# A change to a kernel

A Trainium2 kernel in raw Bass. Each change is traced through the code before it is run; then its result is given, and at the end why.

## The inputs

From the reference program:

~~~python
D_MODEL = 1024
BATCH = 1
SEQ = 512
DEPTH = 1
D_MIX = 2 * D_MODEL
D_CONV = D_MIX // 2
D_LRU = D_MIX - D_CONV
CONV_GROUPS = 8
LRU_HEADS = 8
LRU_HEAD_DIM = D_LRU // LRU_HEADS
CONV_KERNEL = 31
SHORT_CONV = 4
LRU_C = 8.0
D_IN = 3 * D_CONV + 2 * D_LRU
EPS = 1e-6
N_META = 16
GRID_W = 64
Q_BLOCK = 128
ROPE_THETA = 10000.0
MLA_HEADS = 4
Q_LORA = 256
KV_LORA = 128
NOPE_DIM = 128
ROPE_DIM = 64
V_DIM = 128
QK_DIM = NOPE_DIM + ROPE_DIM
GQA_HEADS = 4
GQA_KV_HEADS = 2
GQA_DIM = 128
AXIAL_HALF = GQA_DIM // 2
MLA_WIDTH = MLA_HEADS * V_DIM
GQA_WIDTH = GQA_HEADS * GQA_DIM
MIX_WIDTH = MLA_WIDTH + GQA_WIDTH
IN_SPLITS = (Q_LORA, KV_LORA, ROPE_DIM, GQA_HEADS * GQA_DIM, GQA_KV_HEADS * GQA_DIM, GQA_KV_HEADS * GQA_DIM)
IN_COLS = sum(IN_SPLITS)
IN_OFFSETS = tuple(int(o) for o in np.cumsum(IN_SPLITS)[:-1])
N_EXPERTS = 32
TOP_K = 4
D_FF = D_MODEL
SWIGLU_LIMIT = 7.0
SWIGLU_ALPHA = 1.702
RMS_EPS = 1e-6
LN_EPS = 1e-5
DEEPNORM_ALPHA = (2.0 * DEPTH) ** 0.25
def setup_inputs(seed=0):
    out = dict(first_inputs(seed))
    for name, value in second_inputs(seed + 1).items():
        if name != "x":
            out[name + "_2"] = value
    return out
def setup_inputs(seed=0):
    import zlib
    import numpy as np
    out = dict(_drawn_inputs(seed))
    spreads = {}
    factors = {'dw_b': 4.444,
     'cln_b': 6.888,
     'pw2_b': 3.803,
     'br': 8.0,
     'bi': 4.67,
     'g_q_a_2': 4.67,
     'g_q_gqa_2': 5.606,
     'g_k_gqa_2': 5.089,
     'b_router_2': 3.538,
     'b_gate_up_2': 8.0,
     'b_down_2': 6.41,
     'ln2_b_2': 2.853}
    for name, (base, spread) in spreads.items():
        noise = np.random.default_rng([zlib.crc32(name.encode()), seed]).standard_normal(out[name].shape)
        drawn = base * np.exp(spread * noise) if base else spread * noise
        out[name] = __import__('jax').numpy.asarray(drawn.astype(out[name].dtype))
    for name, factor in factors.items():
        out[name] = (out[name] * factor).astype(out[name].dtype)
    return out
~~~

## The kernel

This version passes the check below. Parts that the changes do not touch are left out, as marked.

~~~python
from contextlib import ExitStack
import math
import concourse.bass as bass
from concourse import mybir
F32 = mybir.dt.float32
F32R = mybir.dt.float32r
I32 = mybir.dt.int32
U32 = mybir.dt.uint32
ALU = mybir.AluOpType
ACT = mybir.ActivationFunctionType
AX = mybir.AxisListType
P = 128
D = 1024
KD = D // P
T = 512
TC = T // P
META = 16
L = T + META
LC = TC + 1
# ... lines 20 to 26 left out
HM = 4
NOPE, ROPE = 128, 64
# ... lines 29 to 76 left out
ADDED = [sum(max(x - 1, 0) for x in FIRST_TAPS[:j]) for j in range(9)]
class Steps:
    def __init__(self, eng, sem):
        self.eng, self.sem, self.n = eng, sem, 0
    def go(self, ins):
        self.n += 1
        ins.then_inc(self.sem, 1)
    def wait(self):
        self.eng.wait_ge(self.sem, self.n)
    def link(self, ins):
        self.go(ins)
        self.wait()
def program(nc, a, out, h1_dram, y_dram):
    slot_rows = nc.dram_tensor("slot_rows", (P * BLOCKS, 2), F32, kind="Internal").ap()
    slot_blocks = slot_rows.rearrange("(p b) w -> p b w", b=BLOCKS)
    with ExitStack() as ctx:
        sems = {}
        def sig(name):
            if name not in sems:
                sems[name] = ctx.enter_context(nc.semaphore(name))
            return sems[name]
        def sb(name, shape, dt=F32):
            return ctx.enter_context(nc.sbuf_tensor(name, shape, dt))
        ps = ctx.enter_context(nc.psum_tensor("ps", [P, 8, 512], F32))
# ... lines 101 to 103 left out
        qk_rows = sb("qk_rows", [P, 2 * P + E])
        small = sb("small", [P, 512])
        split = sb("split", [P, 2, SPLITS, D], F32R)
        xTs = sb("xTs", [P, 2, KD, P], F32R)
# ... lines 108 to 113 stand in the diff
        FILL_AT = ARENA - 842
        arena = sb("arena", [P, ARENA])
        slots = sb("slots", [P, 36])
        bgu = sb("bgu", [P, 2 * D], F32R)
        eo = sb("eo", [P, P], F32R)
        hTm = sb("hTm", [P, 2, KD, META], F32R)
        def ch(name, k=0, n=1):
            o = CHAN[name][0] + k
            return chan[:, o:o + n]
        def cst(name, lo=0, hi=None, p=P):
            o, n = CONST[name]
            return const[0:p, o + lo:o + (n if hi is None else hi)]
# ... lines 126 to 135 stand in the diff
                if len(shape) == 3:
                    v = v.rearrange("p (a b c) -> p a b c", b=shape[1], c=shape[2])
                return v
        m1 = Area()
# ... lines 140 to 168 left out
        flat = [x[:].rearrange("p a k n -> p (a k n)").rearrange("p (k n) -> p k n", n=T) for x in (xTs, aTs)]
        hT_hi, hT_low = halves(flat[0]) + halves(flat[1]), halves(hT_rest) + [bgu[:, q * T:(q + 1) * T] for q in range(4)]
        vc_hi = halves(Area(AT_LRU).take(KD, T, of=arena_r))
        v_tmp = Area(AT_LRU).take(KD, T)
        vc_lo = halves(Area(AT_VC).take(KD, T, of=arena_r))
        scs_lo = halves(Area(AT_V).take(KD, T, of=arena_r))
        scs_hi = hT_hi
        ylru_lo = halves(Area(AT_Y).take(KD, T, of=arena_r))
# ... lines 177 to 215 stand in the diff
        xe = m3.take(D)
        ysb = m3.take(D)
        actv = m3.take(D)
        glu = m3.take(2, T)
# ... lines 220 to 287 left out
        def rows_of(t):
            return P if t < TC else META
        BANK_QN = [4 + j for j in range(HM)]
        ONE = cst("one")
        IDENT = cst("ident")
# ... lines 293 to 303 left out
        def last_use(n):
# ... lines 305 to 314 left out
            if n == T_Q:
                return sig("qp_ps"), TC
            if n == T_KV:
                return sig("vm_ps"), LC
            return sig("w_lo"), N_SPLIT + 4 * (n - T_O + 1)
        ORDER = [TC] + list(range(TC))
        Z_UNITS = [(0, t) for t in ORDER] + [(1, t) for t in range(TC)] + [(2, t) for t in range(LC)]
        Z_WIDE = (448, 512, 512)
# ... lines 323 to 328 stand in the diff
        TURN_BANK = (0, 2, 4, 4)
        BIAS_BANK = (4, 5, 6, 2)
        loads_before = [len([n for n in range(N_PHASE1) if n % RING1 == s_]) if s_ < RING1 else 0 for s_ in range(SLOTS)]
        def both_rows(tt, e):
            ident = cst("ident")
            return tt(eo[:], ident[:, bass.ds(e, 1)].to_broadcast([P, P]), ident[:, bass.ds(e + E, 1)].to_broadcast([P, P]),
# ... lines 335 to 380 left out
        def mix_free(eng, n):
            if n == 2:
                eng.wait_ge(sig("scores_ps"), len(UNITS))
# ... lines 384 to 393 left out
        def _(sp):
# ... lines 395 to 398 left out
            def load(n, dst, src):
                if n >= RING1:
                    sp.wait_ge(*last_use(n - RING1))
                sp.dma_start(dst, src).then_inc(tile_ready[n % RING1], 16)
# ... lines 403 to 417 left out
            for n in range(N_IN2):
                g, kk = n // 2, n % 2
# ... lines 420 to 464 left out
        def _(pool):
# ... lines 466 to 491 left out
            for j in range(KD):
                for q in range(1, FIRST_TAPS[j]):
                    at = ADDED[j] + q - 1
                    pool.wait_ge(sig("tap_made"), MADE[j] + q + 1)
                    if at > 0:
                        pool.wait_ge(sig("tap_added"), at)
                    G.tensor_tensor(vc[:, j, :], vc[:, j, :], tap_out[:, at % 4, :], ALU.add).then_inc(sig("tap_added"), 1)
            pool.wait_ge(sig("slots_stored"), 16)
            pool.wait_ge(sig("u_taken"), N_IN)
            pool.dma_start(gate1[:], a["rows"][:, ROWS["gate_b"]:ROWS["gate_b"] + D].partition_broadcast(P)).then_inc(sig("gateb_in"), 16)
            pool.dma_start(x2[:], a["x"].rearrange("(t p) d -> p t d", p=P)).then_inc(sig("xtok_in"), 16)
            pool.wait_ge(sig("pw2_ready"), 2 * N_PW2)
            pool.dma_start(rows1.rearrange("p a b -> p (a b)"),
                           a["rows"][:, ROWS["final_g"]:ROWS["final_g"] + 3 * D].partition_broadcast(P)).then_inc(sig("rows1_in"), 16)
            pool.dma_start(h[0:META, TC, :], a["meta_tokens_2"][:, :]).then_inc(sig("meta_in"), 16)
            def load_rows(dst, name, n, signal):
                pool.dma_start(dst, a["rows"][:, ROWS[name]:ROWS[name] + n].partition_broadcast(P)).then_inc(signal, 16)
            pool.wait_ge(sig("h_ready"), LC)
            pool.dma_start(tab[:, 0:TC, :], a["tab"][0:T, :].rearrange("(t p) n -> p t n", p=P)).then_inc(sig("tab_in"), 16)
            pool.dma_start(tab[0:META, TC, :], a["tab"][T:L, :]).then_inc(sig("tab_in"), 16)
# ... lines 512 to 588 left out
            with pool.Fori(1, n_items) as m:
                def load_slots(dst, item, signal):
                    b = pool.value_load(bint[0:1, bass.ds(item, 1)], min_val=0, max_val=BLOCKS - 1)
                    pool.dma_start(dst.rearrange("p (o w) -> p o w", o=1), slot_blocks[:, bass.ds(b, 1), :]).then_inc(signal, 16)
# ... lines 593 to 608 left out
        def _(pe):
            mm = nc.tensor.matmul
# ... lines 611 to 630 left out
            def attention(pe):
                mm = nc.tensor.matmul
                def scores(u):
                    hh, qt = UNITS[u]
                    b = 2 * (u % 2)
                    q = slice(qt * P, (qt + 1) * P)
# ... lines 637 to 651 stand in the diff
                        pe.wait_ge(sig("probT"), 2 * u)
                    pe.wait_ge(sig("prob"), u + 1)
                    for c in range(TC):
                        i = nc.tensor.transpose(ps[:, 4, c * P:(c + 1) * P], pr[:, u % 2, c * P:(c + 1) * P], IDENT)
                    i = nc.tensor.transpose(ps[0:META, 5, 0:P], pr[:, u % 2, T:L], IDENT)
                    i.then_inc(sig("probT_ps"), 1)
                def weigh(u):
                    hh, qt = UNITS[u]
                    pe.wait_ge(sig("probT"), 2 * (u + 1))
                    if u >= 2:
                        pe.wait_ge(sig("o_taken"), u - 1)
                    for c in range(LC):
                        r = rows_of(c)
                        if hh < HM:
                            val = vm[0:r, c, hh * P:(hh + 1) * P]
                        else:
# ... lines 668 to 684 stand in the diff
                    i = nc.tensor.transpose(ps[:, TURN_BANK[t] + k // 4, (k % 4) * P:(k % 4 + 1) * P], o_tok[:, t, k * P:(k + 1) * P], IDENT)
                i.then_inc(sig("oT_ps"), 1)
            def item_index(one, bank):
                for c in range(TC):
                    i = mm(ps[:, bank, 0:2], one[:, c, :], dcur[:, c, :], start=(c == 0), stop=(c == TC - 1))
# ... lines 690 to 694 left out
            def experts(pe):
# ... lines 696 to 740 left out
                with pe.Fori(0, n_items) as i:
# ... lines 742 to 746 left out
                    def pair(p, banks, lhs, k, start, stop):
                        for n_ in range(2):
# ... lines 749 to 751 left out
                            product(c, banks, lhs, k + n_, 1, 0, False, False).then_inc(sig("hi_used"), 1)
# ... lines 753 to 800 left out
            for kk in range(KD):
                pe.wait_ge(sig("xsq"), kk + 1)
                mm(ps[:, 4, :], cst("mean"), rep[:, kk % 2, :], start=(kk == 0), stop=(kk == KD - 1)).then_inc(sig("xsq_summed"), 1)
# ... lines 804 to 824 left out
            for n in range(N_IN):
                if n >= 2:
                    pe.wait_ge(sig("u_taken"), n - 1)
                dst = [ps[:, 2 * (n % 2) + half, :] for half in range(2)]
# ... lines 829 to 899 left out
            def turn_h(i):
# ... lines 901 to 909 left out
                for k in range(KD):
                    dst = ps[:, b, k * META:(k + 1) * META] if t == TC else ps[:, b + k // 4, (k % 4) * P:(k % 4 + 1) * P]
# ... lines 912 to 914 left out
            def z_half(unit, kk):
# ... lines 916 to 925 left out
                for q in range(4):
                    k = 4 * kk + q
                    for x_, w_ in THREE:
                        i = mm(ps[0:r, Z_BANK[unit], 0:wd], hz[t][:, x_, k, :], w[w_][:, q, :],
                               start=(k == 0 and (x_, w_) == (0, 0)), stop=(k == KD - 1 and (x_, w_) == (0, 1)))
                if kk == 1:
                    i.then_inc(sig("z_ready"), 1)
                elif unit + 1 == LC:
                    i.then_inc(sig("z_used"), 1)
            def turn_a(o):
                t = ORDER[o]
                r = rows_of(t)
                pe.wait_ge(sig("rotated"), AT_A + o + 1)
                if o >= 1:
                    pe.wait_ge(sig("turned"), o)
# ... lines 941 to 954 stand in the diff
            turn_h(0)
            turn_h(1)
            z_half(0, 0)
# ... lines 958 to 986 left out
            pe.wait_ge(sig("turned"), LC)
            for j in range(HM):
                pe.wait_ge(sig("z"), LC + TC + j + 1)
# ... lines 990 to 996 stand in the diff
                           wq[:, k, :].rearrange("p (h n) -> p h n", h=HM)[:, :, P:192], start=(k == 0), stop=(k == 1))
                i.then_inc(sig("qp_ps"), 1)
            wait_tile(pe, T_KV)
            wkv = tile(T_KV)[:, 0:D]
            pe.wait_ge(sig("z"), 2 * LC + TC)
# ... lines 1002 to 1032 stand in the diff
            def mixed(n, t):
                if n < 2 or t == 0:
                    pe.wait_ge(sig("w_lo"), N_SPLIT + 4 * (n + 1))
                pe.wait_ge(sig("oT_lo"), 2 * (t + 1))
                half, g = n % 2, n // 2
                w = [x.rearrange("p (k n) -> p k n", k=4) for x in mix_parts(n)]
                for kk in range(4):
# ... lines 1040 to 1085 left out
        def _(act):
# ... lines 1087 to 1132 left out
            def weights_high(s):
# ... lines 1134 to 1138 left out
                A(split_parts(s)[0][:, c_], tile(ring_tile(s))[:, c_], ACT.Copy).then_inc(sig("w_hi"), 1)
# ... lines 1140 to 1147 left out
            for k in range(KD):
                act.wait_ge(sig("hT"), k + 1)
                A(hT_hi[k], hT[:, k, :], ACT.Copy).then_inc(sig("hT_hi"), 1)
            weights_high(-N_INR)
            weights_high(-N_INR + 1)
            for n in range(18):
# ... lines 1154 to 1158 left out
                if n < KD:
                    for q in range(FIRST_TAPS[n]):
# ... lines 1161 to 1164 left out
                        else:
                            at = ADDED[n] + q - 1
                            if at >= 4:
                                act.wait_ge(sig("tap_added"), at - 3)
                            A(tap_out[:, at % 4, :], src, ACT.Copy, scale=w).then_inc(sig("tap_made"), 1)
# ... lines 1170 to 1189 left out
            for k in range(KD):
                act.wait_ge(sig("v_pass"), 2 * KD + k + 1)
                A(vc_hi[k], vc[:, k, :], ACT.Copy).then_inc(sig("v_act"), 1)
            gate_sig(N_IN - 1)
            weights_high(1)
            for n in range(N_PW2):
                for m in (2 * n, 2 * n + 1):
# ... lines 1197 to 1199 left out
                    A(scs_hi[m], scs[:, m, :], ACT.Copy).then_inc(sig("parts_hi"), 1)
                weights_high(n + 2)
            split_done(act, N_PW2 - 1)
            for k in range(4):
                A(ylru_hi[k], ylru[:, k, :], ACT.Copy).then_inc(sig("parts_hi"), 1)
# ... lines 1205 to 1217 left out
            def h_out(i):
                t = ORDER[i]
                for q in range(2):
                    act.wait_ge(sig("hT2_ps"), max(2 * i + q + 1, 2))
                    A(hz[t][:, 0, 4 * q:4 * q + 4, :], turned_h(i, q), ACT.Copy).then_inc(sig("hT2"), 1)
            def z_out(unit):
# ... lines 1224 to 1227 left out
                A(z[0:r, t, :], ps[0:r, Z_BANK[unit], 0:wd], ACT.Copy).then_inc(sig("z"), 1)
# ... lines 1229 to 1234 left out
            def a_out(o):
                t = ORDER[o]
                r = rows_of(t)
                tk = slice(t * P, t * P + r)
# ... lines 1239 to 1243 left out
                A(krT[:, tk], ps[:, 0, 3 * P:3 * P + r], ACT.Copy).then_inc(sig("turned"), 1)
            def b_out(t):
                act.wait_ge(sig("turned_ps"), AT_B + t + 1)
                A(qgT[:, :, t * P:(t + 1) * P], ps[:, 1, :].rearrange("p (h n) -> p h n", h=4), ACT.Copy).then_inc(sig("turned"), 1)
            def c_out(t):
                r = rows_of(t)
                act.wait_ge(sig("turned_ps"), AT_C + t + 1)
                A(kgT[:, :, t * P:t * P + r], ps[:, 2 + t % 2, 0:256].rearrange("p (h n) -> p h n", h=2)[:, :, 0:r], ACT.Copy).then_inc(sig("turned"), 1)
            nc.scalar.preload_act_table_set("natural_log_exp_and_others")
            W_Z = N_PW2 + N_OUT
# ... lines 1254 to 1307 left out
            for j in range(HM):
                act.wait_ge(sig("qkn_ps"), j + 1)
                A(qnT[:, j, :], ps[:, BANK_QN[j], :], ACT.Copy).then_inc(sig("qkn"), 1)
            def values_out(t):
                r = rows_of(t)
                act.wait_ge(sig("vm_ps"), t + 1)
                A(vm[0:r, t, :], ps[0:r, BANK_QN[t] if t < TC else 2, :], ACT.Copy).then_inc(sig("vm"), 1)
            for t in range(LC):
                c_out(t)
                if t < HM:
                    act.wait_ge(sig("qkn_ps"), HM + t + 1)
                    A(knT[:, t, 0:T], ps[:, BANK_QN[t], :], ACT.Copy).then_inc(sig("qkn"), 1)
                if t >= 1:
                    values_out(t - 1)
            act.wait_ge(sig("qkn_ps"), 2 * HM + 1)
            A(knT[:, :, T:L], ps[:, 3, 0:HM * META].rearrange("p (h n) -> p h n", h=HM), ACT.Copy).then_inc(sig("qkn"), 1)
# ... lines 1324 to 1330 stand in the diff
                act.wait_ge(sig("nmax"), u + 1)
                if u >= 2:
                    act.wait_ge(sig("probT_ps"), u - 1)
                A(pr[:, u % 2, :].rearrange("p (a b) -> p a b", a=2), ps[:, 2 * (u % 2):2 * (u % 2) + 2, 0:HALF], ACT.Exp,
                  bias=nmaxs[:, u:u + 1], scale=scale, accum_out=psums[:, u:u + 1]).then_inc(sig("prob"), 1)
            def turned(u):
# ... lines 1337 to 1339 left out
                A(pT[:, u % 2, 0:T], ps[:, 4, :], ACT.Copy).then_inc(sig("probT"), 1)
                A(pT[0:META, u % 2, T:LC * P], ps[0:META, 5, 0:P], ACT.Copy).then_inc(sig("probT"), 1)
            def mix_high(i):
                n, kk = i // 4, i % 4
# ... lines 1344 to 1348 left out
                dst = mix_parts(n)[0]
                A(dst[:, kk * 512:(kk + 1) * 512], tile(T_O + n)[:, kk * 512:(kk + 1) * 512], ACT.Copy,
                  scale=ch("g_o", 4 * (n // 2) + kk)).then_inc(sig("w_hi"), 1)
# ... lines 1352 to 1358 left out
            def oT_high(t):
                act.wait_ge(sig("oT_ps"), t + 1)
                for q in range(2):
                    A(oT[t][:, 0, 4 * q:4 * q + 4, :], ps[:, TURN_BANK[t] + q, :].rearrange("p (k n) -> p k n", k=4), ACT.Copy).then_inc(sig("oT"), 1)
            def h1_rstd(t):
                act.wait_ge(sig("ln_var"), t + 1)
                st.link(A(ln_ln[:, t:t + 1], bn_mv[:, t, 1:2], ACT.Ln, bias=cst("eps5")))
                A(ln_rstd[:, t:t + 1], ln_ln[:, t:t + 1], ACT.Exp, scale=-0.5).then_inc(sig("ln_rstd"), 1)
            def h1_out(t):
                act.wait_ge(sig("h1T_ps"), t + 1)
                for q in range(2):
                    A(h1T[:, t % 2, 4 * q:4 * q + 4, :], ps[:, OUT_BANK[t] + q, :].rearrange("p (k n) -> p k n", k=4), ACT.Copy).then_inc(sig("h1T"), 1)
# ... lines 1371 to 1390 left out
            A(bgu[:], bgu_raw, ACT.Copy).then_inc(sig("bgu_hi"), 1)
            act.wait_ge(sig("bias_in"), 48)
            A(bdown, bdown_raw, ACT.Copy).then_inc(sig("bgu_hi"), 1)
            h1_rstd(0)
# ... lines 1395 to 1403 stand in the diff
            for t in range(TC - 1):
                gate_exp(t)
            h1_out(3)
# ... lines 1407 to 1410 left out
            A(gT, ps[:, 5, :], ACT.Copy).then_inc(sig("gT"), 1)
            def high(x, q, bank, signal):
                A(x[:, 0, 4 * q:4 * q + 4, :], ps[:, bank, :].rearrange("p (k n) -> p k n", k=4), ACT.Copy).then_inc(signal, 1)
# ... lines 1414 to 1418 left out
            def output(n):
# ... lines 1420 to 1422 left out
                A(ysb, ps[:, 4:6, :].rearrange("p a b -> p (a b)"), ACT.Copy, scale=gate_s[:]).then_inc(sig("y_ready"), 1)
            with act.Fori(0, n_items) as i:
                def split_high(lo, hi):
                    for c in range(lo, hi):
# ... lines 1427 to 1432 left out
                        A(split[:, 0, c % SPLITS, :], chunk(c), ACT.Copy).then_inc(sig("hi_ready"), 1)
# ... lines 1434 to 1465 left out
        def _(dve):
# ... lines 1467 to 1501 left out
            def one_tap(j, bank):
# ... lines 1503 to 1508 left out
                dst = ps[:, 4 + j % 4, :] if in_bank[j] else vc[:, j, :]
# ... lines 1510 to 1534 left out
            def weights_low(s):
                dve.wait_ge(sig("w_hi"), split_count(s))
                split_free(dve, s)
                c_ = slice(0, split_wide(s))
                hi, lo = split_parts(s)
                V.tensor_tensor(lo[:, c_], tile(ring_tile(s))[:, c_], hi[:, c_], ALU.subtract).then_inc(sig("w_lo"), 1)
            def lru_vec(j):
                r, ig, s, al = (lru[:, q, :] for q in range(4))
                dve.wait_ge(sig("logs"), j + 1)
                V.tensor_tensor(r, r, s, ALU.subtract).then_inc(sig("logd"), 1)
# ... lines 1545 to 1554 left out
            for k in range(KD):
                dve.wait_ge(sig("hT_hi"), k + 1)
                V.tensor_tensor(hT_low[k], hT[:, k, :], hT_hi[k], ALU.subtract).then_inc(sig("hT_low"), 1)
# ... lines 1558 to 1562 left out
            for n in range(N_IN):
# ... lines 1564 to 1572 left out
                elif n < 16:
# ... lines 1574 to 1578 left out
                    x_ = xs[:, j % 2, :]
                    at = 0
                    for q in range(1, STAPS):
                        if q >= 2:
                            conv_taps(1)
                            dve.wait_ge(sig("dve_step"), at)
                        i = V.scalar_tensor_tensor(x_, lxb[:, j % 2, q:q + T], ch("sc_w", j * STAPS + q), x_, ALU.mult, ALU.add)
                        if q < STAPS - 1:
                            st.go(i)
                            at = st.n
# ... lines 1589 to 1594 left out
                else:
# ... lines 1596 to 1602 left out
                    if n == 19:
                        dve.wait_ge(sig("mod_cols"), 2)
                        for k in range(KD):
                            V.tensor_tensor(vc[:, k, :], vc[:, k, :], ps[:, 4, :], ALU.subtract).then_inc(sig("v_pass"), 1)
# ... lines 1607 to 1614 left out
                        for k in range(KD):
                            dve.wait_ge(sig("v_act"), 2 * KD + k + 1)
                            V.tensor_tensor(vc_lo[k], vc[:, k, :], vc_hi[k], ALU.subtract).then_inc(sig("v_pass"), 1)
# ... lines 1618 to 1624 left out
            for k in range(4, KD):
                dve.wait_ge(sig("parts_hi"), k - 3)
                V.tensor_tensor(ylru_lo[k], ylru[:, k, :], ylru_hi[k], ALU.subtract).then_inc(sig("parts"), 1)
# ... lines 1628 to 1632 left out
            for n in range(N_PW2):
# ... lines 1634 to 1636 left out
                for m in (2 * n, 2 * n + 1):
                    dve.wait_ge(sig("parts_hi"), 4 + m + 1)
                    V.tensor_tensor(scs_lo[m], scs[:, m, :], scs_hi[m], ALU.subtract).then_inc(sig("parts"), 1)
                weights_low(n + 2)
            for k in range(4):
                dve.wait_ge(sig("parts_hi"), 4 + KD + k + 1)
                V.tensor_tensor(ylru_lo[k], ylru[:, k, :], ylru_hi[k], ALU.subtract).then_inc(sig("parts"), 1)
# ... lines 1644 to 1678 left out
            def norm_apply(i):
                t = ORDER[i]
                r = rows_of(t)
                st.link(V.scalar_tensor_tensor(h[0:r, t, :], h[0:r, t, :], bn_mv[0:r, t, 0:1], rows1[0:r, 1, :], ALU.subtract, ALU.mult))
                dve.wait_ge(sig("emb_rstd"), i + 1)
                V.scalar_tensor_tensor(h[0:r, t, :], h[0:r, t, :], emb_rstd[0:r, t:t + 1], rows1[0:r, 2, :], ALU.mult, ALU.add).then_inc(sig("h_ready"), 1)
            def h_low(i):
                t = ORDER[i]
                for q in range(2):
                    dve.wait_ge(sig("hT2"), max(2 * i + q + 1, 2))
# ... lines 1689 to 1695 stand in the diff
            weights_low(W_Z)
            norm_stats(0)
            norm_apply(1)
# ... lines 1699 to 1701 left out
            weights_low(W_Z + 1)
# ... lines 1703 to 1709 left out
            def z_sums(unit):
                g, t = Z_UNITS[unit]
                r = rows_of(t)
                z, n_, at = ((zA, 3, 0), (zB, 4, 3), (zC, 2, 7))[g]
# ... lines 1714 to 1725 left out
            rope = rtmp[:, 0, :]
            rope2 = rtmp[:, 1, :]
            def rotate(dst1, dst2, x1, x2_, cos, sin, t1, t2, signal=None):
                st.go(V.tensor_tensor(t1, x1, cos, ALU.mult))
                st.link(V.tensor_tensor(t2, x2_, sin, ALU.mult))
                st.link(V.tensor_tensor(dst1, t1, t2, ALU.subtract))
                st.go(V.tensor_tensor(t1, x1, sin, ALU.mult))
                st.link(V.tensor_tensor(t2, x2_, cos, ALU.mult))
                i = V.tensor_tensor(dst2, t1, t2, ALU.add)
                if signal is None:
                    st.link(i)
                else:
                    i.then_inc(signal, 1)
            def rotate_a(o):
# ... lines 1740 to 1747 left out
                c1, s1 = tab[0:r, t, 0:32], tab[0:r, t, 32:64]
                kr = kr_two[o % 2][0:r, :]
                x1, x2_ = zA[0:r, t, 384:416], zA[0:r, t, 416:448]
                rotate(kr[:, 0:32], kr[:, 32:64], x1, x2_, c1, s1, rope[0:r, 0:32], rope2[0:r, 0:32])
                V.tensor_copy(kr[:, 64:128], kr[:, 0:64]).then_inc(sig("rotated"), 1)
            def rotate_heads(unit):
                g, t = Z_UNITS[unit]
                r = rows_of(t)
                z, n_, at, col0, first, two = ((zB, 4, 0, 0, AT_B, 2), (zC, 2, 4, P, AT_C, 4))[g - 1]
                dve.wait_ge(sig("z_rstd"), unit + 1)
                dve.wait_ge(sig("turned_ps"), first + max(t + 1 - two, 0))
# ... lines 1759 to 1764 left out
                t1 = rope[0:r, 0:n_ * 64].rearrange("p (h a n) -> p h a n", h=n_, a=2)
                t2 = rope2[0:r, 0:n_ * 64].rearrange("p (h a n) -> p h a n", h=n_, a=2)
# ... lines 1767 to 1773 left out
            weights_low(W_Z + 2)
            z_sums(3)
            weights_low(W_Z + 3)
            z_sums(4)
# ... lines 1778 to 1786 stand in the diff
            def rotate_c(t):
# ... lines 1788 to 1817 stand in the diff
                dve.wait_ge(sig("scores_ps"), u + 1)
                st.link(V.tensor_reduce(nmaxs[:, u:u + 1], ps[:, 2 * (u % 2):2 * (u % 2) + 2, 0:HALF], AX.XY, ALU.max))
                V.tensor_scalar(nmaxs[:, u:u + 1], nmaxs[:, u:u + 1], -scale, None, ALU.mult).then_inc(sig("nmax"), 1)
            def output(u):
                hh, qt = UNITS[u]
# ... lines 1823 to 1825 left out
                V.tensor_scalar(o_tok[:, qt, hh * P:(hh + 1) * P], ps[:, 6 + u % 2, 0:P], psums[:, u:u + 1], None, ALU.mult).then_inc(sig("o_taken"), 1)
            def mix_low(i):
                n, kk = i // 4, i % 4
# ... lines 1829 to 1833 left out
                V.scalar_tensor_tensor(lo[:, c_], tile(T_O + n)[:, c_], ch("g_o", 4 * (n // 2) + kk), hi[:, c_], ALU.mult, ALU.subtract).then_inc(sig("w_lo"), 1)
# ... lines 1835 to 1840 left out
            def oT_low(t):
                for q in range(2):
                    dve.wait_ge(sig("oT"), 2 * t + q + 1)
                    V.tensor_tensor(oT[t][:, 1, 4 * q:4 * q + 4, :], ps[:, TURN_BANK[t] + q, :].rearrange("p (k n) -> p k n", k=4),
                                    oT[t][:, 0, 4 * q:4 * q + 4, :], ALU.subtract).then_inc(sig("oT_lo"), 1)
# ... lines 1846 to 1865 left out
            V.tensor_tensor(bgu[E:2 * E, :], bgu_raw[E:2 * E, :], bgu[E:2 * E, :], ALU.subtract).then_inc(sig("bgu_lo"), 1)
            V.tensor_tensor(bdown[2 * E:3 * E, :], bdown_raw[2 * E:3 * E, :], bdown[2 * E:3 * E, :], ALU.subtract).then_inc(sig("bgu_lo"), 1)
# ... lines 1868 to 1907 left out
            def one_hot(dst, expert):
                V.tensor_tensor(dst, cst("iota").rearrange("p (o e) -> p o e", o=1).to_broadcast([P, TC, P]),
                                posm[:, :, expert:expert + 1].to_broadcast([P, TC, P]), ALU.is_equal).then_inc(sig("oh_ready"), 1)
            def low(x, q, bank, signal):
                V.tensor_tensor(x[:, 1, 4 * q:4 * q + 4, :], ps[:, bank, :].rearrange("p (k n) -> p k n", k=4),
                                x[:, 0, 4 * q:4 * q + 4, :], ALU.subtract).then_inc(signal, 1)
# ... lines 1914 to 2141 left out
~~~

## The check

Each version is built for the chip and then run in the instruction-level simulator with its race detector on. The run must end, and the outputs must be finite and agree with the reference within bounds. A version can fail by a data race, a semaphore race, a deadlock, NaN or inf, wrong values, a read of memory that it has not written, or a refusal by the build. The simulator fills memory that was never written with NaN and refuses most reads of bytes that still belong to an earlier tile.

## Change 1, to the kernel above

~~~diff
--- before.py
+++ after.py
@@ -108,6 +108,11 @@
         aTs = sb("aTs", [P, 2, KD, P], F32R)
         ARENA = 29760
         R_FROM, R_TO = 2048, 27552
+        with nc.sbuf_tensor("arena_k", [P, HM * L], F32R) as arena_k:
+            pass
+        with nc.sbuf_tensor("arena_to_g", [P, R_TO], F32):
+            with nc.sbuf_tensor("arena_g", [P, 2 * L], F32R) as arena_g:
+                pass
         with nc.sbuf_tensor("arena_head", [P, R_FROM], F32):
             with nc.sbuf_tensor("arena_r", [P, R_TO - R_FROM], F32R) as arena_r:
                 pass
@@ -126,10 +131,10 @@
         class Area:
             def __init__(self, at=0):
                 self.at = at
-            def take(self, *shape, of=None):
+            def take(self, *shape, of=None, base=R_FROM):
                 n = math.prod(shape)
                 assert self.at + n <= ARENA, (self.at, n)
-                v = arena[:, self.at:self.at + n] if of is None else of[:, self.at - R_FROM:self.at - R_FROM + n]
+                v = arena[:, self.at:self.at + n] if of is None else of[:, self.at - base:self.at - base + n]
                 self.at += n
                 if len(shape) == 2:
                     v = v.rearrange("p (a b) -> p a b", b=shape[1])
@@ -177,39 +182,52 @@
         ylru_hi = halves(Area(AT_VC).take(4, T, of=arena_r)) + halves(Area(AT_LXB).take(4, T, of=arena_r))
         x2 = Area(0).take(TC, D)
         m2 = Area(0)
-        qnT = m2.take(HM, T)
+        squares_at = Area(0)
+        knT_lo = m2.take(HM, L, of=arena_k, base=0)
         rtmp = m2.take(2, 384)
         tab = m2.take(LC, 192)
         assert m2.at <= KD * T
         m2 = Area(KD * T)
         qanT = m2.take(2, T)
         kvanT = m2.take(L)
-        krT = m2.take(L)
-        qpT = m2.take(2, T)
+        krT, krT_lo = m2.take(L, of=arena_r), m2.take(L, of=arena_r)
+        qp2 = m2.take(4, P, of=arena_r)
         AT_H = m2.at
         pr = Area(KD * T).take(2, L)
         wrouter = Area(AT_H - KD * E).take(KD, E)
         h = m2.take(LC, D)
+        kgT_lo = [Area(m2.at - D + g * L).take(L, of=arena_r) for g in range(2)]
+        m2.take(32)
         after_h = m2.at
         hz = [xTs, aTs, m2.take(2, KD, P, of=arena_r), m2.take(2, KD, P, of=arena_r), hTm]
-        m2.take(2 * P - P)
+        m2.take(P - 48)
         at_z = m2.at
         zA = m2.take(LC, 448)
         zB = m2.take(TC, 512)
         zC = m2.take(LC, 512)
-        knT = m2.take(HM, L)
-        qgT = m2.take(4, T)
-        kgT = m2.take(2, L)
+        knT = m2.take(HM, L, of=arena_r)
+        qgT = m2.take(4, T, of=arena_r)
+        kgT = m2.take(2, L, of=arena_g, base=R_TO)
+        heads = lambda x: x.rearrange("p (h n) -> p h n", n=P)
+        qnT, qnT_lo = [x[:].rearrange("p a k n -> p (a k n)").rearrange("p (h n) -> p h n", h=HM) for x in (xTs, aTs)]
+        qgT_lo = bgu[:].rearrange("p (h n) -> p h n", h=4)
+        zC_r = Area(at_z + 448 * LC + 512 * TC).take(LC, 512, of=arena_r)
+        rope_pair = lambda x: x.rearrange("p a (h n) -> p a h n", n=P)
+        qpT = [[(0, rope_pair(zC_r[:, 0:2, 0:256]))], [(0, rope_pair(zC_r[:, 2:4, 0:256]))], [(0, qp2.rearrange("p (a h) n -> p a h n", a=2))],
+               [(0, rope_pair(zC_r[:, 4:5, 0:256])), (2, rope_pair(Area(at_z + 3840).take(1, 256, of=arena_r)))]]
         rot = m2.take(9 * P)
         kr_two = [rot[:, 8 * P:9 * P], rot[:, 7 * P:8 * P]]
         m2 = Area(at_z)
         vm = m2.take(LC, 512)
         pT = m2.take(2, LC * P)
         junk = Area(ARENA - D).take(D)
-        o_junk = zC[:, 3:5, 0:256]
-        qrot = Area(at_z + 5 * 512).take(TC, 256)
+        o_junk = rtmp.rearrange("p a n -> p (a n)")[:, 0:512].rearrange("p (a b) -> p a b", a=2)
+        qrot = Area(at_z + 5 * 512).take(2, 512)
         o_tok = Area(after_h).take(TC, D)
         oT = [xTs, aTs, Area(2048).take(2, KD, P, of=arena_r), Area(after_h).take(2, KD, P, of=arena_r)]
+        def rope_ps(t, first, part):
+            n = 2 * part.shape[1]
+            return ps[:, BANK_QN[t], first * P:(first + n) * P].rearrange("p (a h n) -> p a h n", h=2, n=P)
         h1 = h
         h1T = Area(KD * T).take(2, KD, P)
         m3 = Area(0)
@@ -323,6 +341,11 @@
         Z_BANK = [1, 4, 5, 6, 7] + [4, 5, 6, 7] + [4, 5, 6, 7, 3]
         Z_ENDS = (LC, LC + TC, 2 * LC + TC)
         AT_A, AT_B, AT_C, AT_QP = 0, LC, LC + TC, 2 * LC + TC
+        LO_B, LO_QN = LC, LC + TC
+        LO_C, LO_KN = [LO_QN + HM + 2 * t for t in range(TC)] + [LO_QN + 3 * HM], [LO_QN + HM + 2 * t + 1 for t in range(TC)]
+        LO_QP = LO_QN + 3 * HM + 2
+        LO_END = LO_QP + TC
+        QP_DONE = [2 * HM + 1 + n for n in (1, 2, 3, 5)]
         HALF = L // 2
         UNITS = [(hh, qt) for qt in range(TC) for hh in range(8)]
         OUT_BANK = (6, 0, 2, 4)
@@ -637,15 +660,19 @@
                     if u >= 2:
                         pe.wait_ge(sig("prob"), u - 1)
                     keys = [(ps[:, b + n, 0:HALF], slice(n * HALF, (n + 1) * HALF)) for n in range(2)]
-                    for dst, kk in keys:
-                        if hh < HM:
-                            mm(dst, qnT[:, hh, q], knT[:, hh, kk], start=True, stop=False)
-                        else:
-                            i = mm(dst, qgT[:, hh - HM, q], kgT[:, (hh - HM) // 2, kk], start=True, stop=True)
-                    for dst, kk in keys:
-                        if hh < HM:
-                            pb = ROPE * (hh % 2)
-                            i = mm(dst, qpT[pb:pb + ROPE, hh // 2, q], krT[pb:pb + ROPE, kk], start=False, stop=True)
+                    if hh < HM:
+                        mine = (qnT[:, hh, q], qnT_lo[:, hh, q]), (knT[:, hh, :], knT_lo[:, hh, :])
+                    else:
+                        mine = (qgT[:, hh - HM, q], qgT_lo[:, hh - HM, q]), (kgT[:, (hh - HM) // 2, :], kgT_lo[(hh - HM) // 2])
+                    for x_, w_ in ((0, 0), (0, 1), (1, 0)):
+                        for dst, kk in keys:
+                            i = mm(dst, mine[0][x_], mine[1][w_][:, kk], start=((x_, w_) == (0, 0)), stop=(hh >= HM and x_ == 1))
+                    if hh < HM:
+                        first, part = qpT[qt][-1] if hh >= qpT[qt][-1][0] else qpT[qt][0]
+                        j = hh - first
+                        for kr in (krT, krT_lo):
+                            for dst, kk in keys:
+                                i = mm(dst, part[:, j // 2, j % 2, :], kr[:, kk], start=False, stop=(kr is krT_lo))
                     i.then_inc(sig("scores_ps"), 1)
                 def turn(u):
                     if u >= 1:
@@ -668,17 +695,18 @@
                             val = zC[0:r, c, 256 + (hh - HM) // 2 * P:256 + ((hh - HM) // 2 + 1) * P]
                         i = mm(ps[:, 6 + u % 2, 0:P], pT[0:r, u % 2, c * P:(c + 1) * P], val, start=(c == 0), stop=(c == LC - 1))
                     i.then_inc(sig("o_ps"), 1)
-                pe.wait_ge(sig("qkn"), 2 * HM + 1)
-                pe.wait_ge(sig("qpT"), TC)
+                pe.wait_ge(sig("qk_lo"), LO_END)
                 scores(0)
                 scores(1)
                 for u in range(len(UNITS)):
                     turn(u)
+                    if u >= 1:
+                        weigh(u - 1)
                     if u >= len(UNITS) - 2:
                         turn_o(u - len(UNITS) + 2)
                     if u + 2 < len(UNITS):
                         scores(u + 2)
-                    weigh(u)
+                weigh(len(UNITS) - 1)
             def turn_o(t):
                 pe.wait_ge(sig("o_norm"), 2 * (t + 1))
                 for k in range(KD):
@@ -941,14 +969,18 @@
                 for j in range(4):
                     if j < 2 and t == TC:
                         continue
+                    if j == 3 and o >= 1:
+                        pe.wait_ge(sig("qk_lo"), o)
                     src = zA[0:r, t, j * P:(j + 1) * P] if j < 3 else kr_two[o % 2][0:r, :]
                     i = nc.tensor.transpose(ps[:, 0, j * P:j * P + r], src, cst("ident", 0, r, r))
                 i.then_inc(sig("turned_ps"), 1)
             def turn_heads(t, n_, src, bank, first):
                 r = rows_of(t)
                 pe.wait_ge(sig("rotated"), first + t + 1)
-                if t >= 1:
-                    pe.wait_ge(sig("turned"), first + t)
+                if n_ == 4 and t >= 1:
+                    pe.wait_ge(sig("qk_lo"), LO_B + t)
+                if n_ == 2 and t >= 2:
+                    pe.wait_ge(sig("qk_lo"), LO_C[t - 2] + 1)
                 for j in range(n_):
                     i = nc.tensor.transpose(ps[:, bank, j * P:j * P + r], src[0:r, j * P:(j + 1) * P], cst("ident", 0, r, r))
                 i.then_inc(sig("turned_ps"), 1)
@@ -990,7 +1022,7 @@
                 for k in range(2):
                     i = mm(ps[:, BANK_QN[j], :], wq[:, k, j * 192:j * 192 + P], qanT[:, k, :], start=(k == 0), stop=(k == 1))
                 i.then_inc(sig("qkn_ps"), 1)
-            pe.wait_ge(sig("turned"), LC + TC)
+            pe.wait_ge(sig("qk_lo"), LO_B + TC)
             for t in range(TC):
                 for k in range(2):
                     i = mm(ps[:, t // 2, t % 2 * 256:(t % 2 + 1) * 256], qanT[:, k, t * P:(t + 1) * P],
@@ -1002,31 +1034,29 @@
             def values(t):
                 r = rows_of(t)
                 if t < TC:
-                    pe.wait_ge(sig("qkn"), HM + t + 1)
+                    pe.wait_ge(sig("qk_lo"), LO_KN[t] + 1)
                 else:
-                    pe.wait_ge(sig("turned"), 2 * LC + TC)
+                    pe.wait_ge(sig("qk_lo"), LO_C[TC] + 1)
                 bank = BANK_QN[t] if t < TC else 2
                 mm(ps[0:r, bank, :], kvanT[:, t * P:t * P + r],
                    wkv.rearrange("p (h n) -> p h n", h=HM)[:, :, P:256], start=True, stop=True).then_inc(sig("vm_ps"), 1)
             for t in range(LC):
                 turn_heads(t, 2, rot[:, t % 4 * 256:t % 4 * 256 + 256], 2 + t % 2, AT_C)
                 if t < HM:
-                    pe.wait_ge(sig("qkn"), t + 1)
+                    pe.wait_ge(sig("qk_lo"), LO_QN + t + 1)
                     mm(ps[:, BANK_QN[t], :], wkv[:, t * 256:t * 256 + P], kvanT[:, 0:T], start=True, stop=True).then_inc(sig("qkn_ps"), 1)
                 if t >= 1:
                     values(t - 1)
+            pe.wait_ge(sig("qk_lo"), LO_C[TC - 1] + 1)
             for j in range(HM):
                 i = mm(ps[:, 3, j * META:(j + 1) * META], wkv[:, j * 256:j * 256 + P], kvanT[:, T:L], start=True, stop=True)
             i.then_inc(sig("qkn_ps"), 1)
             values(TC)
             for t in range(TC):
                 pe.wait_ge(sig("rotated"), AT_QP + t + 1)
-                if t < 2:
-                    pe.wait_ge(sig("vm"), t + 1)
-                else:
-                    pe.wait_ge(sig("qpT"), t - 1)
-                for j in range(2):
-                    i = nc.tensor.transpose(ps[:, BANK_QN[t % 2], j * P:(j + 1) * P], qrot[:, t, j * P:(j + 1) * P], IDENT)
+                pe.wait_ge(sig("vm"), t + 1)
+                for j in range(HM):
+                    i = nc.tensor.transpose(ps[:, BANK_QN[t], j * P:(j + 1) * P], qrot[:, t % 2, j * P:(j + 1) * P], IDENT)
                 i.then_inc(sig("qpT_ps"), 1)
             pe.wait_ge(sig("vm"), LC)
             attention(pe)
@@ -1324,7 +1354,8 @@
             values_out(TC)
             for t in range(TC):
                 act.wait_ge(sig("qpT_ps"), t + 1)
-                A(qpT[:, :, t * P:(t + 1) * P], ps[:, BANK_QN[t % 2], 0:256].rearrange("p (h n) -> p h n", h=2), ACT.Copy).then_inc(sig("qpT"), 1)
+                for first, part in qpT[t]:
+                    A(part, rope_ps(t, first, part), ACT.Copy).then_inc(sig("qkn"), 1)
             def probs(u):
                 hh, qt = UNITS[u]
                 scale = (NOPE + ROPE) ** -0.5 if hh < HM else P ** -0.5
@@ -1395,9 +1426,9 @@
             h1_rstd(1)
             h1_out(0)
             h1_rstd(2)
-            h1_rstd(3)
             h1_out(1)
             h1_out(2)
+            h1_rstd(3)
             def gate_exp(t):
                 act.wait_ge(sig("best"), t + 1)
                 A(gates[:, t, :], v8[:, t, 0:TOPK], ACT.Exp, bias=nv0[:, t:t + 1], accum_out=gsum[:, t:t + 1]).then_inc(sig("gate_exp"), 1)
@@ -1689,7 +1720,7 @@
                     V.tensor_tensor(hz[t][:, 1, 4 * q:4 * q + 4, :], turned_h(i, q), hz[t][:, 0, 4 * q:4 * q + 4, :], ALU.subtract).then_inc(sig("hT_lo"), 1)
             W_Z = N_PW2 + N_OUT
             ss = z_ss.rearrange("p (t s) -> p t s", t=LC)
-            sq_two = [qnT[:, x, :] for x in range(2)]
+            sq_two = [squares_at.take(T) for x in range(2)]
             st.link(V.memset(z_ss, 1.0))
             norm_stats(TC)
             norm_apply(0)
@@ -1778,9 +1809,58 @@
             weights_low(W_Z + 4)
             dve.wait_ge(sig("tab_in"), 32)
             dve.wait_ge(sig("rows2_in"), 16)
+            def lo_of(low_, ps_, high_):
+                V.tensor_tensor(low_, ps_, high_, ALU.subtract).then_inc(sig("qk_lo"), 1)
+            def kr_low(o):
+                t = ORDER[o]
+                tk = slice(t * P, t * P + rows_of(t))
+                dve.wait_ge(sig("turned"), o + 1)
+                lo_of(krT_lo[:, tk], ps[:, 0, 3 * P:3 * P + rows_of(t)], krT[:, tk])
+            def qg_low(t):
+                dve.wait_ge(sig("turned"), AT_B + t + 1)
+                tk = slice(t * P, (t + 1) * P)
+                lo_of(qgT_lo[:, :, tk], ps[:, 1, :].rearrange("p (h n) -> p h n", h=4), qgT[:, :, tk])
+            def kg_low(t):
+                r = rows_of(t)
+                dve.wait_ge(sig("turned"), AT_C + t + 1)
+                for g in range(2):
+                    i = V.tensor_tensor(kgT_lo[g][:, t * P:t * P + r], ps[:, 2 + t % 2, g * P:g * P + r], kgT[:, g, t * P:t * P + r], ALU.subtract)
+                i.then_inc(sig("qk_lo"), 1)
+            def qn_low(j):
+                dve.wait_ge(sig("qkn"), j + 1)
+                lo_of(qnT_lo[:, j, :], ps[:, BANK_QN[j], :], qnT[:, j, :])
+            def kn_low(j):
+                dve.wait_ge(sig("qkn"), HM + j + 1)
+                lo_of(knT_lo[:, j, 0:T], ps[:, BANK_QN[j], :], knT[:, j, 0:T])
+            def qp_low(t):
+                dve.wait_ge(sig("qkn"), QP_DONE[t])
+                for first, part in qpT[t]:
+                    lower = part[ROPE:P]
+                    i = V.tensor_tensor(lower, rope_ps(t, first, part)[ROPE:P], lower, ALU.subtract)
+                i.then_inc(sig("qk_lo"), 1)
+            def rotate_qp(t):
+                dve.wait_ge(sig("qp_ps"), t + 1)
+                qv = ps[:, t // 2, t % 2 * 256:(t % 2 + 1) * 256].rearrange("p (h b n) -> p h b n", h=HM, b=2)
+                dv = qrot[:, t % 2, :].rearrange("p (h d b n) -> p h d b n", h=HM, d=2, b=2)
+                c1 = tab[:, t, 0:32].rearrange("p (o n) -> p o n", o=1).to_broadcast([P, HM, 32])
+                s1 = tab[:, t, 32:64].rearrange("p (o n) -> p o n", o=1).to_broadcast([P, HM, 32])
+                t1 = rope[:, 0:128].rearrange("p (h n) -> p h n", h=HM)
+                t2 = rope2[:, 0:128].rearrange("p (h n) -> p h n", h=HM)
+                both = lambda x: x.rearrange("p h (o n) -> p h o n", o=1).to_broadcast([P, HM, 2, 32])
+                st.go(V.tensor_tensor(t1, qv[:, :, 0, :], c1, ALU.mult))
+                st.link(V.tensor_tensor(t2, qv[:, :, 1, :], s1, ALU.mult))
+                if t >= 2:
+                    dve.wait_ge(sig("qpT_ps"), t - 1)
+                st.link(V.tensor_tensor(dv[:, :, :, 0, :], both(t1), both(t2), ALU.subtract))
+                st.go(V.tensor_tensor(t1, qv[:, :, 0, :], s1, ALU.mult))
+                st.link(V.tensor_tensor(t2, qv[:, :, 1, :], c1, ALU.mult))
+                V.tensor_tensor(dv[:, :, :, 1, :], both(t1), both(t2), ALU.add).then_inc(sig("rotated"), 1)
+                dve.wait_ge(sig("rotated"), AT_QP + t + 1)
             for i in range(LC):
                 rotate_a(i)
                 dve.wait_ge(sig("rotated"), AT_A + i + 1)
+                if i >= 2:
+                    kr_low(i - 2)
             def rotate_b(t):
                 rotate_heads(LC + t)
                 dve.wait_ge(sig("rotated"), AT_B + t + 1)
@@ -1788,30 +1868,42 @@
                 rotate_heads(LC + TC + t)
                 dve.wait_ge(sig("rotated"), AT_C + t + 1)
             z_sums(LC)
+            kr_low(3)
             z_sums(LC + 1)
+            kr_low(4)
             rotate_b(0)
             z_sums(LC + 2)
             rotate_b(1)
             z_sums(LC + 3)
+            weights_low(W_Z + 5)
+            qg_low(0)
             rotate_b(2)
-            weights_low(W_Z + 5)
+            qg_low(1)
             rotate_b(3)
+            qg_low(2)
             z_sums(LC + TC)
             z_sums(LC + TC + 1)
-            for t in range(LC):
-                rotate_c(t)
+            rotate_c(0)
+            qg_low(3)
+            for t in range(LC - 1):
+                if t >= 1:
+                    rotate_c(t)
                 if t + 2 < LC:
                     z_sums(LC + TC + t + 2)
+            for j in range(HM):
+                qn_low(j)
+            rotate_c(LC - 1)
             for t in range(TC):
-                dve.wait_ge(sig("qp_ps"), t + 1)
-                qv = ps[:, t // 2, t % 2 * 256:(t % 2 + 1) * 256].rearrange("p (h b n) -> p h b n", h=HM, b=2)
-                dv = qrot[:, t, :].rearrange("p (h b n) -> p h b n", h=HM, b=2)
-                c1 = tab[:, t, 0:32].rearrange("p (o n) -> p o n", o=1).to_broadcast([P, HM, 32])
-                s1 = tab[:, t, 32:64].rearrange("p (o n) -> p o n", o=1).to_broadcast([P, HM, 32])
-                t1 = rope[:, 0:128].rearrange("p (h n) -> p h n", h=HM)
-                t2 = rope2[:, 0:128].rearrange("p (h n) -> p h n", h=HM)
-                rotate(dv[:, :, 0, :], dv[:, :, 1, :], qv[:, :, 0, :], qv[:, :, 1, :], c1, s1, t1, t2, sig("rotated"))
-                dve.wait_ge(sig("rotated"), AT_QP + t + 1)
+                kg_low(t)
+                kn_low(t)
+                if t >= 1:
+                    rotate_qp(t - 1)
+            kg_low(TC)
+            dve.wait_ge(sig("qkn"), 2 * HM + 1)
+            lo_of(knT_lo[:, :, T:L], ps[:, 3, 0:HM * META].rearrange("p (h n) -> p h n", h=HM), knT[:, :, T:L])
+            rotate_qp(TC - 1)
+            for t in range(TC):
+                qp_low(t)
             def nmax(u):
                 hh, qt = UNITS[u]
                 scale = (NOPE + ROPE) ** -0.5 if hh < HM else P ** -0.5
~~~

### Trace

1. Hunks in diff order.
 - New views: `arena_k`, `arena_g`.
 - `take` gains `base`.
 - Arena map: `knT_lo`, `krT_lo`, `qp2`, `kgT_lo`, `qnT`/`qnT_lo` in `xTs`/`aTs`, `qgT_lo` in `bgu`, `qpT` pieces in `zC_r`, `o_junk` in `rtmp`, `qrot` with two slots.
 - Constants for `qk_lo`: `LO_*`; for `qkn`: `QP_DONE`.
 - PE: `scores` with three products (banks 0 to 3); `weigh` one unit later; waits in `turn_a` (bank 0), `turn_heads` (banks 1 to 3), `values`; qp transposes into `BANK_QN[t]`.
 - ACT: qp copies now increment `qkn`; `h1_rstd(3)` moves behind `h1_out(2)`.
 - DVE: low-part helpers, `rotate_qp`, a new order of calls.

2. Arena sums. `knT_lo` 0..2112, `rtmp` ..2880, `tab` ..3840, under 4096. From 4096: `qanT` ..5120, `kvanT` ..5648, `krT` ..6176, `krT_lo` ..6704, `qp2` ..7216, `h` ..12336, 32 more to 12368. The two `hz` tiles end at 16464, plus 80 gives `at_z` = 16544, as before (12320+4096+128). `zA` ..18784, `zB` ..20832, `zC` ..23392, `knT` ..25504, `qgT` ..27552 = `R_TO`. `kgT` ..28608, `rot` ..29760 = `ARENA`. `arena_g` holds 2*528 = 1056, exactly `kgT`; `arena_k` holds 2112. The map fits.

3. Do the reused bytes collide? `kgT_lo` is 11312..12368: `h[:, TC]` and the 32 spare. The meta row's transpose is first on PE and `kg_low` follows much later PE products. `qnT` in `xTs`/`aTs` is written after `qkn_ps`, behind all z products in PE order. `oT[0]` overwrites `xTs` only after `turn_o(0)` at u=30, issued behind `scores(31)` from u=29; the Trainium skill states that matmuls complete in program order. The `qpT` tail 20384..20640 lies after `pT` (19104..20384). These close. `o_junk` (2112..2624) lies under `oT[2]` (2048..4096); its users are left out.

4. Operand rules. The score products pair F32R views with F32R views. `qp_low` works on partitions 64..127 in both PSUM and SBUF. Rows 64..127 of the duplicated q hold the low part against the duplicated rope key, so the sum is (hi+lo)·key. Sound.

5. `qk_lo` counts by DVE order. `kr_low` 0..4 gives 5; `qg_low` 0..3 gives 9; `qn_low` 0..3 gives 13; `kg_low(0)` 14, `kn_low(0)` 15; then 16, 17, 18, 19; `kg_low(3)` 20, `kn_low(3)` 21; `kg_low(4)` 22; meta low 23; four `qp_low` reach 27. The constants: `LO_B`=5, `LO_QN`=9, `LO_C`=[13,15,17,19,21], `LO_KN`=[14,16,18,20], `LO_QP`=23, `LO_END`=27. All agree. `qkn` passes 9, then 10, 11, 12, 14: `QP_DONE` agrees.

6. Early waits. Can `turn_a` and `kr_low` block each other? `turn_a(1)` waits `qk_lo`>=1 at j=3; `kr_low(0)` runs after `rotate_a(2)` and needs only `turned`>=1. `turn_a(4)` needs 4 = `kr_low(3)`, placed after `z_sums(LC)` and needing `turned`>=4. The printed waits form no cycle, though waits in `rotate_a` are left out. There is a bank question: transposes j=0..2 of `turn_a(1)` write bank 0 while `kr_low(0)` may read columns 384 on of bank 0. The only new wait sits at j==3, so these accesses have no order. The Trainium skill's PSUM page says to guard by bank × quadrant, not by address. This is a possible bank conflict; in likely timing the three transposes finish while DVE is in `rotate_a(2)`.

7. Middle waits. The PE qp products wait `qk_lo`>=9, which `qg_low(3)` gives after `rotate_c(0)`. The k products for t=0..3 wait 10..13, given by `qn_low`. `turn_heads` for C waits 14 at t=2, 16 at t=3 and 18 at t=4; `values(0..3)` wait 15, 17, 19, 21. The meta product waits `LO_C[3]+1` = 20. Each is reached if DVE advances to `kn_low(3)`.

8. DVE in that loop, by hand:
 `for t in range(TC): kg_low(t); kn_low(t); if t >= 1: rotate_qp(t - 1)`.
 t=0: counts 14, 15. t=1: 16, 17, `rotate_qp(0)`, no slot wait. t=2: 18, 19, `rotate_qp(1)`, no slot wait. t=3: 20, 21, `rotate_qp(2)`. Inside it `if t >= 2: dve.wait_ge(sig("qpT_ps"), t - 1)` demands `qpT_ps`>=1. `qk_lo` stands at 21 here.

9. Who raises `qpT_ps`? PE does, in the loop `for t in range(TC)` that transposes `qrot`, after `values(TC)`. For t=TC, `values` takes the else branch: `pe.wait_ge(sig("qk_lo"), LO_C[TC] + 1)`, which is 22. Count 22 comes from `kg_low(TC)`, written on DVE after the whole loop, therefore behind `rotate_qp(2)`. PE waits for 22 before its first qp transpose; DVE waits for that transpose before it can give 22.

10. Could another increment break the cycle? The printed `lo_of` and final `.then_inc(sig("qk_lo"), 1)` calls are all on DVE in the order of step 5, and the constants match those counts exactly, so no spare increment exists. The qp transpose increments are the only printed ones on `qpT_ps`, and ACT merely waits on it. With two `qrot` slots the wait for t=2 is real. The old code held four slots and had no such wait. DVE's waits are in queue order, so `kg_low(4)` cannot pass it.

11. Remaining places. In attention, `weigh(u-1)` follows `turn(u)`; `turn(u)` waits on `probT` 2u, supplied by ACT's copies of the previous unit, which need no `weigh` behind `turn(u)`. The `h1_rstd(3)` move depends on left-out DVE lines.

12. Weighing. The bank 0 overlap in step 6 is possible and depends on timing. The cycle in steps 8 and 9 holds on every schedule: DVE at `qpT_ps`>=1 with `qk_lo`=21, PE at `qk_lo`>=22. The run should stop there before attention begins.

Verdict before the run: it deadlocks (chance of passing: 3 in 100).

### Result

The version failed with a data race.

~~~text
PsumBankConflict: PSUM bank conflict (core 0): DVE READ(ps) and the earlier PE WRITE(ps) both use PSUM bank 0, partitions 0-31, and nothing orders them: the earlier instruction is PE instruction #1661 and engine DVE is only synchronized with PE instructions through #1646.
Prior Instruction I-2718 :  PE Matmult out=[dt.float32@ps_set+256:[[4096, 128], [1, 128]]] in=[dt.float32@const_set:[[858, 128], [1, 128]], dt.float32@arena_set+16800:[[29760, 128], [1, 128]]] start_tensor_calc=True stop_tensor_calc=True is_transpose=True tile_size=(128, 128) tile_position=(0, 0) 
Current Instruction I-7014 : DVE TensorTensor wait:S[turned]>=1 out=[dt.float32r@arena_r_set+4640:[[25504, 128], [1, 16]]] in=[dt.float32@ps_set+384:[[4096, 128], [1, 16]], dt.float32r@arena_r_set+4112:[[25504, 128], [1, 16]]] op=AluOpType.subtract  update:S[qk_lo]++1
~~~

## Trying a fix

Step 6: the PE write at `ps` 256 is `turn_a(1)`, j=2; the DVE read at 384 is `kr_low(0)`. The `qk_lo` wait must precede every bank 0 transpose. The deadlock of steps 8 and 9 remains, so `rotate_qp(2)` also moves behind `kg_low(TC)`.

~~~diff
--- before.py
+++ after.py
@@ -967,9 +967,9 @@
                 if o >= 1:
                     pe.wait_ge(sig("turned"), o)
+                if o >= 1:
+                    pe.wait_ge(sig("qk_lo"), o)
                 for j in range(4):
                     if j < 2 and t == TC:
                         continue
-                    if j == 3 and o >= 1:
-                        pe.wait_ge(sig("qk_lo"), o)
                     src = zA[0:r, t, j * P:(j + 1) * P] if j < 3 else kr_two[o % 2][0:r, :]
                     i = nc.tensor.transpose(ps[:, 0, j * P:j * P + r], src, cst("ident", 0, r, r))
@@ -1897,9 +1897,10 @@
                 kg_low(t)
                 kn_low(t)
-                if t >= 1:
+                if 1 <= t < TC - 1:
                     rotate_qp(t - 1)
             kg_low(TC)
             dve.wait_ge(sig("qkn"), 2 * HM + 1)
             lo_of(knT_lo[:, :, T:L], ps[:, 3, 0:HM * META].rearrange("p (h n) -> p h n", h=HM), knT[:, :, T:L])
+            rotate_qp(TC - 2)
             rotate_qp(TC - 1)
             for t in range(TC):
~~~

Bank 0 is rewritten only after `kr_low(o - 1)`; the skipped-over transposes signal nothing, so no cycle is added. `kg_low(TC)` now gives 22 before `rotate_qp(2)` waits, and PE can raise `qpT_ps`. The order of `qk_lo` and `rotated` counts stays. The remaining risk is later code never reached: `o_junk` under `oT[2]`, and the moved `h1_rstd(3)`, both resting on left-out lines. Chance of passing: 70 in 100.

The patched version passed the check.

The run bears out both hunks together: `kr_low` now precedes the next bank 0 transpose, and the run ends. Neither was run alone, so the deadlock is recounted, not shown; the patched version was not run on a chip. This is a cure. It gives up overlap of transposes j=0 to 2 with `kr_low(o - 1)`, and `rotate_qp(2)` now waits behind the meta low part.

## Why change 1 failed

The deciding rule is two engines in one bank × quadrant unordered, whatever the columns; the Trainium skill's PSUM page gives it. Before the change the printed code had only ACT's copies read these results, and the wait on `turned` ahead of the loop covered all four transposes. The new DVE reader got its wait only at `j == 3`.

On a chip (not run) the page gives `PSUM_COLLISION` and mostly wrong reads if the accesses overlap in time. Nothing here prevents that overlap.

The trace in hindsight. Step 12 went wrong, not the search. Step 6 had already found the exact pair, ending "This is a possible bank conflict; in likely timing the three transposes finish while DVE is in `rotate_a(2)`". It was assumed that the race counts only if the accesses meet in time. The check asks whether a wait orders them, and the `j == 3` condition showed that missing order before the run.

Step 12 also left out position. `kr_low(0)` stands in the `for i in range(LC)` loop at i=2, far ahead of `rotate_qp(2)` on the same DVE queue, so the race is reached before the deadlock.

The cycle of steps 8 and 9 recounts correctly.

To carry over. When a second engine starts reading a PSUM bank that a loop refills, check that the refill's first write to the same bank × quadrant, not only the one to the same columns, is ordered after that read. In forecasting which fault the check reports, an unordered pair that an engine reaches earlier in its queue comes before a certain deadlock behind it; both still need a cure.
